# Two-layer adaLN trunk: attention, SSD, LRU branches and routed experts

A Trainium2 kernel in Tile, and a series of changes to it. Each change is traced through the code, then its result is given.

The kernel traces two layers in which normalized, modulated activations feed attention, SSD and LRU branches, followed by an output projection and 16 pairs of routed experts. Weights stream through `Ring`, which prefetches `w` tiles by DMA from the sync queue into a pool of 41 `page` slots; `Pages.live` and `reserve` bound the prefetch. `Job` objects split the `tok`, `feat`, `branch` and `out` weights into high and low F32R parts and run their matmuls into `pm` banks, those of `out` into `pside` banks too, while generator threads in `Side` interleave the branch work through `pside` banks and ten `half` tiles. ScalarE runs activations and copies, VectorE and GpSimd the elementwise work, and `overflow` holds a conditional loop over all 32 experts for tokens beyond `CAP`. Tile's tracking of reads and writes on tiles orders the engines, and slot releases order the reuse of memory.

## The inputs

The reference program's inputs, by name, type and shape:

~~~text
x: float32 [1, 256, 1024]
c: float32 [1, 1024]
positions: int32 [1, 256]
ada_w: float32 [2, 1024, 6144]
ada_b: float32 [2, 6144]
norm1_g: float32 [2, 1024]
norm2_g: float32 [2, 1024]
w_in: float32 [2, 1024, 16416]
ssd_conv_w: float32 [2, 4, 4096]
ssd_conv_b: float32 [2, 4096]
ssd_dt_bias: float32 [2, 32]
ssd_a_log: float32 [2, 32]
ssd_d: float32 [2, 32]
ssd_norm_g: float32 [2, 2048]
lru_conv_w: float32 [2, 4, 1280]
lru_conv_b: float32 [2, 1280]
lru_w_r: float32 [2, 16, 80, 80]
lru_b_r: float32 [2, 1280]
lru_w_i: float32 [2, 16, 80, 80]
lru_b_i: float32 [2, 1280]
lru_lambda: float32 [2, 1280]
w_br_attn: float32 [2, 512, 1024]
w_br_ssd: float32 [2, 2048, 1024]
w_br_lru: float32 [2, 1280, 1024]
w_out: float32 [2, 1024, 1024]
router_wg: float32 [2, 1024, 4]
router_bg: float32 [2, 4]
router_we: float32 [2, 1024, 4, 8]
router_be: float32 [2, 4, 8]
exp_w_gate: float32 [2, 32, 1024, 512]
exp_w_up: float32 [2, 32, 1024, 512]
exp_w_down: float32 [2, 32, 512, 1024]
final_g: float32 [1024]
~~~

## The kernel

This version passes the check below. Parts that the changes do not touch are left out, as marked.

~~~python
import math
from collections import deque
from contextlib import ExitStack, nullcontext
import numpy as np
import concourse.bass as bass
import concourse.tile as tile
from concourse import mybir
F32 = mybir.dt.float32
F32R = mybir.dt.float32r
I32 = mybir.dt.int32
AF = mybir.ActivationFunctionType
OP = mybir.AluOpType
AX = mybir.AxisListType
DEPTH = 2
EPS = 1e-6
NEG = -1e30
CAP = 64
SSD_EVERY = 4
N_PAGES, N_HALF = 41, 10
DENSE, BRANCH, OUT, MOE, MOE_END = (4, 8), (99, 9), (99, 3), (99, 4), (99, 18)
Q0, K0, V0, Z0, X0, DT0, LG0, LX0, MG0 = 0, 1536, 3072, 4608, 6656, 10752, 10784, 12064, 13344
def _chunks():
    ch = []
    def put(kind, i, c0, n=512):
        ch.append((kind, i, [(c0, c0 + n)]))
    b0, c0 = X0 + 2048, X0 + 3072
    for s in range(2):
        put("B", s, b0 + 512 * s)
        put("C", s, c0 + 512 * s)
        put("X", 2 * s, X0 + 1024 * s)
        put("X", 2 * s + 1, X0 + 1024 * s + 512)
    for g in range(3):
        put("v", g, V0 + 512 * g)
    for hp in range(4):
        for kind, base in (("q", Q0), ("k", K0)):
            ch.append((kind, hp, [(base + (8 * g + 2 * hp + j) * 64 + 32 * e, base + (8 * g + 2 * hp + j) * 64 + 32 * e + 32)
                                  for e in range(2) for g in range(3) for j in range(2)]))
    for i in range(4):
        put("z", i, Z0 + 512 * i)
    for n in range(2):
        put("m", (n, 1), MG0 + 1024 + 512 * n)
    put("lx", 0, LX0)
    put("lx", 1, LX0 + 512)
    ch.append(("lxg", 0, [(LX0 + 1024, LX0 + 1280), (LG0, LG0 + 256)]))
    put("lg", 0, LG0 + 256)
    put("lg", 1, LG0 + 768)
    for b in (0, 2):
        for n in range(2):
            put("m", (n, b), MG0 + 1024 * b + 512 * n)
    return ch
CHUNKS = _chunks()
CHUNK_W = [sum(hi - lo for lo, hi in pieces) for _, _, pieces in CHUNKS]
CHUNK_AT = [1024 * sum(CHUNK_W[:i]) for i in range(len(CHUNKS) + 1)]
def _straddles(i):
    return 0 < i < 10 and (128 * i) % 80 != 0
LRU_B = [0]
for _i in range(10):
    LRU_B.append(LRU_B[-1] + (4 if _straddles(_i) else 2))
_COLS = {}
# ... lines 60 to 65 left out
NCOL = _nc
_CONST = {}
def _consts():
    i = np.arange(128)
    parts = []
    def put(name, a):
        off = sum(p.shape[1] for p in parts)
        _CONST[name] = (off, off + a.shape[1])
        parts.append(np.ascontiguousarray(a, dtype=np.float32))
    le = (i[:, None] <= i[None, :]).astype(np.float32)
    put("ident", np.eye(128))
    put("le", le)
    put("ones", np.ones((128, 128)))
    put("le2", le)
    put("gt", 1.0 - le)
    put("sel", i[:, None] % 32 == 0)
    put("fold", i[:, None] % 32 == np.arange(32)[None, :])
    masks = []
    for dil, win in ((1, 128), (4, 512), (16, 2048)):
        m = []
        for q0, nk in ((0, 128), (128, 256)):
            d = (i[:, None] + q0) - np.arange(nk)[None, :]
            m.append(np.where((d >= 0) & (d <= win) & (d % dil == 0), 0.0, NEG))
        masks.append(m)
    for b in range(2):
        put(f"mask{b}", np.concatenate([m[b] for m in masks], axis=1))
    put("freq", np.broadcast_to((np.float32(10000.0) ** (-np.arange(32, dtype=np.float32) / np.float32(32)))[None],
                                (128, 32)))
    put("slot", np.broadcast_to(np.arange(1, CAP + 1, dtype=np.float32)[None], (128, CAP)))
    put("w4", np.broadcast_to(np.arange(4, 0, -1, dtype=np.float32)[None], (128, 4)))
    put("w8", np.broadcast_to(np.arange(8, 0, -1, dtype=np.float32)[None], (128, 8)))
    return np.concatenate(parts, axis=1)
CONSTS = _consts()
def bc(ap, shape):
    return ap.to_broadcast(shape)
class Pages:
    def __init__(self, pool, n):
        self.pool, self.n, self.live, self.on_free = pool, n, 0, None
        self.peak = 0
    def get(self, shape, dtype, name):
        assert self.live < self.n, name
        self.live += 1
        self.peak = max(self.peak, self.live)
        return self.pool.tile(shape, dtype, name=name, tag="page")
    def free(self, n=1):
        self.live -= n
        if self.on_free:
            self.on_free()
class Ring:
    def __init__(self, nc, pages, loads):
        self.nc, self.pages, self.loads = nc, pages, deque(loads)
        self.ready = deque()
        self.reserve = 0
        self.ahead = 8
        pages.on_free = self.pump
        self.on = False
    def start(self):
        self.on = True
        self.pump()
    def pump(self):
        while self.on and self.loads and len(self.ready) < self.ahead and self.pages.live < self.pages.n - self.reserve:
            self.issue()
    def issue(self):
        shape, src = self.loads.popleft()
        t = self.pages.get(shape, F32, "w")
        self.nc.sync.dma_start(t, src)
        self.ready.append(t)
    def take(self):
        if not self.ready:
            self.issue()
        t = self.ready.popleft()
        self.pump()
        return t
class Side:
    def __init__(self):
        self.clock, self.threads = 0, []
    def add(self, gen):
        self.threads.append([self.clock, gen])
    def tick(self, most=3):
        self.clock += 1
        n = 0
        for t in list(self.threads):
            if n >= most:
                break
            if t[0] <= self.clock:
                n += 1
                try:
                    t[0] = self.clock + next(t[1])
                except StopIteration:
                    self.threads.remove(t)
    def drain(self, keep=0):
        while len(self.threads) > keep:
            self.tick(99)
def trunk(tc, a, out, dbg=None):
    nc = tc.nc
    ctx = ExitStack()
    with ctx:
        cpool = ctx.enter_context(tc.tile_pool(name="const", bufs=1))
        small = ctx.enter_context(tc.tile_pool(name="small", bufs=1))
        ppool = ctx.enter_context(tc.tile_pool(name="pages", bufs=N_PAGES))
        psum = ctx.enter_context(tc.tile_pool(name="ps", bufs=1, space=bass.MemoryType.PSUM))
        Trunk(tc, nc, a, out, cpool, small, ppool, psum, dbg).run()
class Trunk:
    def __init__(self, tc, nc, a, out, cpool, small, ppool, psum, dbg):
        self.tc, self.nc, self.a, self.out = tc, nc, a, out
        self.cpool, self.small, self.psum = cpool, small, psum
        self.dbg = dbg
        self.pages = Pages(ppool, N_PAGES)
        self.side = Side()
        self.nmain = 0
        self.nsplit = 0
        self.table_op = None
    def dump(self, name, ap):
        if self.dbg and name in self.dbg:
            self.nc.gpsimd.dma_start(self.dbg[name], ap)
    def const(self, name):
        lo, hi = _CONST[name]
        return self.cn[:, lo:hi]
    def col(self, l, name):
        lo, hi = _COLS[name]
        return self.cols[l][:, lo:hi]
    def k(self, shape, name, bufs=2, dtype=F32):
        return self.small.tile(shape, dtype, name=name, tag=name, bufs=bufs)
    def half(self, shape, name, dtype=F32):
        return self.small.tile(shape, dtype, name=name, tag="half", bufs=N_HALF)
    def warm(self, f, after):
        t = self.k([128, 1], "warm", 1)
        self.act(t, after, f, scale=0.0)
    def pm(self):
        t = self.psum.tile([128, 512], F32, name="pm", tag="pm", bufs=4)
        return t
    def ps(self):
        t = self.psum.tile([128, 512], F32, name="pside", tag="pside", bufs=4)
        return t
    def after(self, ins):
        return self.tc.issue_after(ins) if ins else nullcontext()
    def mm(self, o, l, r, start=True, stop=True):
        return self.nc.tensor.matmul(o, l, r, start=start, stop=stop, skip_group_check=True)
    def mm3(self, o, lh, ll, rh, rl, start, stop):
        self.mm(o, lh, rh, start, False)
        self.mm(o, lh, rl, False, False)
        self.mm(o, ll, rh, False, stop)
    def tr(self, o, i):
        self.nc.tensor.transpose(o, i, self.ident)
    def act(self, o, i, f, **kw):
        if f in (AF.Copy, AF.Identity, AF.Square):
            self.nc.scalar.activation(out=o, in_=i, func=f, **kw)
            return
        with self.after(self.table_op):
            self.table_op = self.nc.scalar.activation(out=o, in_=i, func=f, **kw).ins
    def copy(self, o, i):
        self.nc.scalar.activation(out=o, in_=i, func=AF.Copy)
    def tt(self, o, x, y, op):
        self.nc.vector.tensor_tensor(out=o, in0=x, in1=y, op=op)
    def ts(self, o, x, s1, op0, s2=None, op1=None):
        if op1 is None:
            self.nc.vector.tensor_scalar(o, x, s1, None, op0=op0)
        else:
            self.nc.vector.tensor_scalar(o, x, s1, s2, op0=op0, op1=op1)
    def stt(self, o, x, s, y, op0, op1):
        self.nc.vector.scalar_tensor_tensor(out=o, in0=x, scalar=s, in1=y, op0=op0, op1=op1)
    def rmax(self, o, x):
        self.nc.vector.tensor_reduce(out=o, in_=x, axis=AX.X, op=OP.max)
    def rsum(self, o, x):
        self.nc.vector.tensor_reduce(out=o, in_=x, axis=AX.X, op=OP.add)
    def split_act(self, hi, lo, src, n=None):
        self.copy(hi, src)
        self.tt(lo, src, hi.bitcast(F32), OP.subtract)
    def run(self):
        nc, a = self.nc, self.a
        self.cn = self.cpool.tile([128, CONSTS.shape[1]], F32, name="cn")
        self.cols = [self.cpool.tile([128, NCOL], F32, name=f"cols{l}") for l in range(DEPTH)]
        self.rows = [self.cpool.tile([128, 100], F32, name=f"rows{l}") for l in range(DEPTH)]
        self.x = [self.pages.get([128, 1024], F32, f"x{b}") for b in range(2)]
        cT = self.cpool.tile([128, 8], F32, name="cT")
        pos = self.cpool.tile([128, 2], I32, name="pos")
        nc.scalar.dma_start(cT, a["c"])
        for b in range(2):
            nc.scalar.dma_start(self.x[b], a["x"][b * 128:(b + 1) * 128])
        nc.scalar.dma_start(self.cols[0], a["cols"][0])
        nc.scalar.dma_start(self.cn, a["consts"])
        nc.gpsimd.dma_start(pos, a["positions"])
        nc.gpsimd.dma_start(self.rows[0], a["rows"][0])
        nc.gpsimd.dma_start(self.cols[1], a["cols"][1])
        nc.gpsimd.dma_start(self.rows[1], a["rows"][1])
        self.ident = self.const("ident")
        self.eps = self.cpool.tile([128, 1], F32, name="eps")
        nc.vector.memset(self.eps, EPS)
        self.ler = self.cpool.tile([128, 128], F32R, name="ler")
        self.gtr = self.cpool.tile([128, 128], F32R, name="gtr")
        self.acol = [self.cpool.tile([128, 32], F32, name=f"acol{l}") for l in range(DEPTH)]
        ca = self.k([128, 8], "ca", 1)
        self.act(ca, cT, AF.Silu)
        self.c32 = self.cpool.tile([128, 8, 32], F32, name="c32")
        nc.vector.tensor_copy(self.c32, bc(ca[:, :, None], [128, 8, 32]))
        jobs = self.jobs = [self.layer_jobs(l) for l in range(DEPTH)]
        loads = []
        for l in range(DEPTH):
            for phase in jobs[l]:
                for j in phase:
                    loads += j.loads
            loads += self.expert_loads(l)
        self.ring = Ring(nc, self.pages, loads)
        self.dense_claim()
        self.ring.reserve, self.ring.ahead = 6, 99
        self.ring.start()
        self.pos_in = pos
        for l in range(DEPTH):
            self.layer(l, jobs[l])
        self.final()
    def rope_tables(self, pos):
        nc = self.nc
        pf = self.k([128, 2], "pf", 1)
        nc.vector.tensor_copy(pf, pos)
        self.cos = self.cpool.tile([128, 2, 32], F32, name="cos")
        self.sin = self.cpool.tile([128, 2, 32], F32, name="sin")
        self.nsin = self.cpool.tile([128, 2, 32], F32, name="nsin")
        ang = self.k([128, 2, 32], "ang", 1)
        kk = self.k([128, 2, 32], "angk", 1)
        for b in range(2):
            self.ts(ang[:, b], self.const("freq"), pf[:, b:b + 1], OP.mult)
        big = 12582912.0
        self.ts(kk, ang, 1.0 / (2 * math.pi), OP.mult, big, OP.add)
        self.ts(kk, kk, big, OP.subtract)
        c1 = 6.28125
        c2 = 0.0019350051879882812
        c3 = 2 * math.pi - c1 - c2
        for c in (c1, c2, c3):
            self.stt(ang, kk, -c, ang, OP.mult, OP.add)
        self.ts(ang, ang, math.pi - 1e-6, OP.min, -(math.pi - 1e-6), OP.max)
        self.act(self.sin, ang, AF.Sin)
        self.stt(kk, ang, -1.0, ang, OP.mult, OP.max)
        self.ts(kk, kk, -1.0, OP.mult, math.pi / 2, OP.add)
        self.act(self.cos, kk, AF.Sin)
        self.ts(self.nsin, self.sin, -1.0, OP.mult)
    def ada_job(self, l, n, kind, i):
        return Job(self, "ada", [([128, 2, 512], self.a["ada_w"][l, n, q]) for q in range(4)], (l, n, kind, i))
    def ada_finish(self, job):
        l, n, kind, i = job.arg
        co, sel = self.half([128, 512], "cond"), self.const("sel")
        self.copy(co, job.banks[0])
        p = self.ps()
        if kind == "g":
            if i % 2 == 0:
                g = self.pages.get([128, 1024], F32, "gate")
                src = self.a["ada_b"][l:l + 1, (2 + 3 * (i // 2)) * 1024:(3 + 3 * (i // 2)) * 1024]
                self.nc.gpsimd.dma_start(g, bass.AP(tensor=src.tensor, offset=src.offset, ap=[[0, 128], [1, 1024]]))
                self.gate[l, i // 2] = g
            g = self.gate[l, i // 2]
            self.mm(p, bc(sel, [128, 128]), co)
            o = g[:, (i % 2) * 512:(i % 2) * 512 + 512]
            self.tt(o, p, o, OP.add)
            return
        for t in range(4):
            self.mm(p[:, t:t + 1], co[:, t * 128:(t + 1) * 128], sel)
        o = self.acol[l][:, i:i + 4]
        bias = {0: "bsc1", 8: "bsh1", 16: "bsc2", 24: "bsh2"}[i - i % 8]
        b = self.col(l, bias)[:, i % 8:i % 8 + 4]
        self.tt(o, p[:, 0:4], b, OP.add)
        if i < 8 or 16 <= i < 24:
            g = self.col(l, "n1" if i < 8 else "n2")[:, i % 8:i % 8 + 4]
            self.stt(o, o, 1.0, g, OP.add, OP.mult)
    def rstd(self, o, ss, n):
        self.act(o, ss, AF.Sqrt, scale=1.0 / n, bias=self.eps)
        self.nc.vector.reciprocal(o, o)
    def norm(self, b, junk):
        ss = self.k([128, 2], "ss", 4)
        for n in range(2):
            sl = slice(512 * n, 512 * n + 512)
            self.act(junk[:, sl], self.x[b][:, sl], AF.Square, accum_out=ss[:, n:n + 1])
            if n == 0:
                self.ts(ss[:, 0:1], ss[:, 0:1], 1.0 / 1024, OP.mult, EPS, OP.add)
        r = self.k([128, 1], "rs", 4)
        self.act(r, ss[:, 1:2], AF.Sqrt, scale=1.0 / 1024, bias=ss[:, 0:1])
        self.nc.vector.reciprocal(r, r)
        return r
    def dense_claim(self):
        self.hT, self.hh, self.hl = [[self.pages.get([128, 4, 256], d, n) for h in range(2)]
                                     for n, d in (("hT", F32), ("hh", F32R), ("hl", F32R))]
    def dense_norm(self, l):
        self.dg = []
        for b in range(2):
            d = self.half([128, 128], "dg")
            self.ts(d, self.ident, self.norm(b, self.hh[b].rearrange("p k t -> p (k t)")), OP.mult)
            self.dg.append(d)
    def dense_T(self, l):
        for kp in range(4):
            p = self.ps().rearrange("p (k t) -> p k t", k=2)
            for k in range(2):
                kc = 2 * kp + k
                for b in range(2):
                    self.mm(p[:, k, b * 128:(b + 1) * 128], self.x[b][:, kc * 128:(kc + 1) * 128], self.dg[b])
            h, s = kp // 2, slice(2 * (kp % 2), 2 * (kp % 2) + 2)
            self.modulate(l, 0, kp, p)
            self.split_act(self.hh[h][:, s], self.hl[h][:, s], self.hT[h][:, s])
        self.pages.free(2)
    def modulate(self, l, which, kp, p):
        gs = self.acol[l][:, 16 * which:16 * which + 8]
        sh = self.acol[l][:, 16 * which + 8:16 * which + 16]
        for k in range(2):
            kc = 2 * kp + k
            o = self.hT[kc // 4][:, kc % 4]
            if k:
                self.act(o, p[:, k], AF.Identity, scale=gs[:, kc:kc + 1], bias=sh[:, kc:kc + 1])
            else:
                self.ts(o, p[:, k], gs[:, kc:kc + 1], OP.mult, sh[:, kc:kc + 1], OP.add)
    def x_T(self, kp, xn):
        p = self.ps().rearrange("p (k t) -> p k t", k=2)
        for k in range(2):
            kc = 2 * kp + k
            for b in range(2):
                self.tr(p[:, k, b * 128:(b + 1) * 128], xn[b][:, kc * 128:(kc + 1) * 128])
        return p
    def router_start(self, l):
        gs, sh = self.acol[l][:, 16:24], self.acol[l][:, 24:32]
        wr = self.k([128, 8, 36], "wr", 1)
        self.nc.gpsimd.dma_start(wr, self.a["w_router"][l])
        yield 1
        p = self.ps()
        for kc in range(8):
            self.mm(p[:, 0:36], bc(sh[:, kc:kc + 1], [128, 128]), wr[:, kc], kc == 0, kc == 7)
        self.rbias = self.k([128, 36], "rbias", 1)
        self.tt(self.rbias, p[:, 0:36], self.rows[l][:, 64:100], OP.add)
        self.tt(wr, wr, bc(gs[:, :, None], [128, 8, 36]), OP.mult)
        self.wr = wr
    def logits(self, n):
        if n == 0:
            self.lbank = self.pm()
        for kp in (2 * n, 2 * n + 1):
            p = self.x_T(kp, self.x)
            o = self.hT[kp // 2][:, 2 * (kp % 2):2 * (kp % 2) + 2]
            self.copy(o[:, 0], p[:, 0])
            self.nc.vector.tensor_copy(o[:, 1], p[:, 1])
            for k in range(2):
                kc = 2 * kp + k
                for b in range(2):
                    self.mm(self.lbank[:, b * 36:b * 36 + 36], o[:, k, b * 128:(b + 1) * 128], self.wr[:, kc], kc + b == 0, kc == 7)
    def layer_jobs(self, l):
# ... lines 404 to 413 left out
        for ci, (kind, i, _) in enumerate(CHUNKS):
# ... lines 415 to 419 left out
            if kind == "m":
                n, b = i
                lo, hi = {1: (0, 8), 0: (8, 10), 2: (10, 15)}[b]
                main.append(Job(self, "branch", [([128, 2, 512], a["w_br"][l, n, q]) for q in range(lo, hi)], (l, n, b)))
            if kind == "lg" and i == 1:
                main.append(Job(self, "lru", [([128, LRU_B[2 * q + 2] - LRU_B[2 * q], 128],
                                               a["lru_w"][l][:, LRU_B[2 * q]:LRU_B[2 * q + 2]]) for q in range(5)], (l,)))
            if ci >= 1 and extra:
                main.append(extra.pop(0))
            if kind in ("lx", "lxg", "lg") and gates:
                main.append(gates.pop(0))
        assert not extra and not gates
        loads = []
        for h in range(2):
            for n in range(2):
                loads += [([128, 2, 512], a["w_out"][l, n, 2 * h + q]) for q in range(2)]
        main.append(Job(self, "out", loads, (l,)))
        return [pre, main]
    def layer(self, l, phases):
        self.l = l
        if l == 0:
            self.gate = {}
            self.begin(phases[0])
            self.dense_norm(l)
            self.rope_tables(self.pos_in)
            self.nc.vector.tensor_copy(self.ler, self.const("le"))
            self.nc.vector.tensor_copy(self.gtr, self.const("gt"))
            self.go_on()
        else:
            self.dense_norm(l)
        self.begin(phases[1])
        self.layer_start(l)
        self.ring.ahead, self.ring.reserve = DENSE
        self.dense_T(l)
        self.dump(f"hT{l}", self.hT[0])
        self.go_on()
        self.dump(f"x1_{l}", self.x[0])
        self.moe(l)
        self.dump(f"x2_{l}", self.x[0])
    LEAD = 4
    def begin(self, jobs):
        self.seq = [(j, q) for j in jobs for q in range(len(j.loads))]
        self.split_to = 0
        self.prepare_to(self.LEAD)
    def prepare_to(self, n):
        while self.split_to < min(n, len(self.seq)):
            j, q = self.seq[self.split_to]
            j.prepare(q)
            self.split_to += 1
    def go_on(self):
        pend = None
        for i, (j, q) in enumerate(self.seq):
            if q == 0 and j.kind == "tok" and j.arg[1] == "m" and j.arg[2][1] != 1:
                self.ring.ahead, self.ring.reserve = BRANCH
            if j.kind == "out":
                self.ring.ahead, self.ring.reserve = OUT
                if q == 0:
                    self.xn, self.hT = [[self.pages.get([128, 1024], F32, n).rearrange(r, t=256) for b in range(2)]
                                        for n, r in (("xn", "p (k t) -> p (k t)"), ("hT", "p (k t) -> p k t"))]
            self.prepare_to(i + self.LEAD + 1)
            j.product(q)
            if pend is not None:
                pend.finish()
                pend = None
            if q == len(j.loads) - 1:
                pend = j
            self.side.tick()
        if pend is not None:
            pend.finish()
        self.side.drain()
# ... lines 490 to 506 left out
    def layer_start(self, l):
        self.xbc, self.yT, self.merged, self.rot = {}, {}, {}, {}
        self.lx, self.lg, self.vt = {}, {}, {}
        self.attn_left = 4
        self.ssd_left = 8
        self.dt = None
    def dt_start(self, l, bank):
        t = self.half([128, 256], "dtT")
        self.copy(t, bank[:, 0:256])
        self.side.add(self.dt_part(l, t))
# ... lines 517 to 547 left out
    def chunk_done(self, job):
        l, kind, i = job.arg
        B = job.banks
# ... lines 551 to 593 left out
        elif kind == "m":
# ... lines 595 to 598 left out
            self.sg = sg
    def conv(self, o, src, w, b):
        self.act(o, src, AF.Identity, scale=w[:, 3:4], bias=b)
        for s in (1, 2, 3):
            self.stt(o[:, s:], src[:, :256 - s], w[:, 3 - s:4 - s], o[:, s:], OP.mult, OP.add)
    def rope(self, src, b):
        o = self.half([128, 6, 2, 32], "rot")
        t = self.half([128, 6, 2, 32], "rott")
        s4 = src[:, 0:384].rearrange("p (e h f) -> p e h f", e=2, h=6)
        self.tt(o.rearrange("p h e f -> p e h f"), s4, bc(self.cos[:, b][:, None, None, :], [128, 2, 6, 32]), OP.mult)
        self.tt(t[:, :, 0], s4[:, 1], bc(self.nsin[:, b][:, None, :], [128, 6, 32]), OP.mult)
        self.tt(t[:, :, 1], s4[:, 0], bc(self.sin[:, b][:, None, :], [128, 6, 32]), OP.mult)
        self.tt(o, o, t, OP.add)
        return o
    def attn_pair(self, l, hp):
        T = {}
# ... lines 615 to 649 left out
        P = [[Pa[:, j], Pb[j]] for j in range(2)]
# ... lines 651 to 685 left out
    def ssd_groups(self, l, groups):
        yield 1
        while self.dt is None:
            yield 1
        for g in groups:
            self.ssd_group(l, g)
            yield SSD_EVERY
        self.pages.free(2)
    def ssd_group(self, l, g):
        Bt = self.xbc["B", g // 4][:, g % 4]
        Ct = self.xbc["C", g // 4][:, g % 4]
        X = self.xbc["X", g // 2]
        xo = 2 * (g % 2)
        hs = slice(4 * g, 4 * g + 4)
        le = bc(self.const("le")[:, None, :], [128, 4, 128])
        L = self.pages.get([128, 2, 4, 128], F32, "L")
        for c in range(2):
            R = self.pages.get([128, 2, 4, 128], F32R, "R")
            for i, av in enumerate((self.avh, self.avl)):
                self.tt(R[:, i], bc(av.bitcast(F32)[:, c, hs][:, :, None], [128, 4, 128]), le, OP.mult)
            p = self.ps()
            for i in range(2):
                self.mm(p, self.gtr, R[:, i].rearrange("p h l -> p (h l)"), i == 0, i == 1)
            self.act(L[:, c], p.rearrange("p (h l) -> p h l", h=4), AF.Exp)
            self.pages.free()
        pcb, pxt = self.ps(), self.ps()
        self.mm(pcb[:, 0:256], Bt[:, 0:128], Ct)
        self.mm(pcb[:, 256:384], Bt[:, 128:256], Ct[:, 128:256])
        for c in range(2):
            for j in range(2):
                self.tr(pxt[:, c * 256 + j * 128:c * 256 + j * 128 + 128], X[:, xo + j, c * 128:(c + 1) * 128])
        cb = self.half([128, 3, 128], "cb")
        m3 = self.cn[:, _CONST["le"][0]:_CONST["le2"][1]]
        self.tt(cb.rearrange("p a b -> p (a b)"), pcb[:, 0:384], m3, OP.mult)
        D = self.pages.get([128, 1024], F32, "D")
        xd = D[:, 0:512].rearrange("p (c h d) -> p c h d", c=2, h=4)
        x0 = D[:, 512:768].rearrange("p (h d) -> p h d", h=4)
        E = D[:, 768:1024].rearrange("p (j t) -> p j t", j=2)
        p = self.ps().rearrange("p (j t) -> p j t", j=4)
        for j in range(2):
            for e in range(2):
                h = 4 * g + 2 * j + e
                self.mm(p[64 * e:64 * e + 64, j], bc(self.av[:, 1, h:h + 1], [128, 64]), self.const("le"))
        self.act(E, p[:, 0:2], AF.Exp)
        self.tt(xd, pxt.rearrange("p (c h d) -> p c h d", c=2, h=4), bc(self.dt[:, :, hs][:, :, :, None], [128, 2, 4, 64]), OP.mult)
        self.tt(x0, xd[:, 0], bc(self.dec[:, hs][:, :, None], [128, 4, 64]), OP.mult)
        for c in range(2):
            self.tt(L[:, c], L[:, c], bc(cb[:, 2 * c][:, None, :], [128, 4, 128]), OP.mult)
        pz = self.ps().rearrange("p (j t) -> p j t", j=4)
        for j in range(2):
            self.mm(pz[:, j], x0[:, 2 * j:2 * j + 2].rearrange("p h d -> p (h d)"), cb[:, 1])
        self.tt(E, E, pz[:, 0:2], OP.mult)
        p = self.ps().rearrange("p (j t) -> p j t", j=2)
        for j in range(2):
            for c in range(2):
# ... lines 741 to 749 left out
    def gate_z(self, l, i, z):
# ... lines 751 to 770 left out
        if i == 3:
# ... lines 772 to 777 left out
            self.yT[1] = self.zT
    def third(self, u, name, dtype=F32):
        return self.pages.get([128, 4, 256], dtype, name) if u < 2 else self.half([128, 2, 256], name, dtype)
    def lru_gates(self, l, part, w):
# ... lines 782 to 784 left out
        def x(i):
            return self.lx[i // 4][:, i % 4]
        def done(i):
            p = self.lp.pop(i)
            r, ig = self.lr[i // 4][:, i % 4], self.li[i // 4][:, i % 4]
            self.act(r, p[:, 0], AF.Sigmoid, bias=self.col(l, "lbr")[:, i:i + 1])
            self.act(ig, p[:, 1], AF.Sigmoid, bias=self.col(l, "lbi")[:, i:i + 1])
            self.act(self.lt[i // 4][:, i % 4], r, AF.Tanh, scale=self.k8[:, 0, i:i + 1])
            self.tt(ig, ig, x(i), OP.mult)
# ... lines 794 to 841 left out
    def wait(self, b):
        while b not in self.yT:
            self.side.tick(99)
        return self.yT[b]
    def branch_done(self, job):
        l, n, b = job.arg
        B = job.banks
# ... lines 849 to 860 left out
        if b == 2:
# ... lines 862 to 874 left out
            if n == 1:
                self.warm(AF.Sqrt, mg[:, 1, 0:1])
                self.pages.free(4)
    def out_done(self, job):
        g = self.gate[job.arg[0], 0]
        for n in range(2):
            for b in range(2):
                t = self.half([128, 512], "ot")
                sl = slice(512 * n, 512 * n + 512)
                self.tt(t, job.banks[2 * n + b], g[:, sl], OP.mult)
                self.tt(self.x[b][:, sl], self.x[b][:, sl], t, OP.add)
            self.logits(n)
        self.pages.free(5)
    def expert_loads(self, l):
        a, out = self.a, []
        for i in range(16):
            for w, nq in (("exp_g", 4), ("exp_u", 4), ("exp_d", 4)):
                for q in range(nq):
                    for e in (2 * i, 2 * i + 1):
                        out.append(([128, 2, 512], a[w][l, e, q]))
        return out
    def route(self, l, r):
# ... lines 897 to 913 left out
        def first_max(o, x, mx, wts, r, n):
            t = self.k([128, r, 1], f"rfm{r}", 2)
            self.rmax(mx, x)
            yield
            self.tt(o, x, bc(mx, [128, r, n]), OP.is_equal)
            yield
            self.tt(o, o, bc(wts[:, None, :], [128, r, n]), OP.mult)
            yield
            self.rmax(t, o)
            yield
            self.tt(o, o, bc(t, [128, r, n]), OP.is_equal)
            yield
        def experts():
            yield from first_max(o1, le, m1, self.const("w8"), 8, 8)
            self.stt(lx, o1, -3e38, le, OP.mult, OP.add)
            yield
            yield from first_max(o2, lx, m2, self.const("w8"), 8, 8)
        def groups():
            yield from first_max(oh, gl, m, self.const("w4"), 2, 4)
            self.tt(eg, gl, bc(m, [128, 2, 4]), OP.subtract)
            yield
            self.act(eg, eg, AF.Exp)
            yield
            self.rsum(pg, eg)
            yield
# ... lines 939 to 944 left out
        A = self.k([128, 2, 4, 8], "rA", 1)
# ... lines 946 to 965 left out
        W = self.W = self.k([128, 2, 32], "rW", 1)
# ... lines 967 to 975 left out
        def rest():
            self.stt(self.wo, self.pos, float(CAP) + 0.5, W, OP.is_gt, OP.mult)
            self.rmax(mf, p2[:, 64:96])
            nc.vector.tensor_copy(self.most, mf)
        return rest
    def moe(self, l):
# ... lines 982 to 995 left out
        def gather(i):
            SS = self.half([128, 2, 2, 128], "S")
# ... lines 998 to 1022 left out
        def up_part(i):
            xe, SwT = st[i]
            pb = []
            for w in range(2):
                p = self.pm()
                for q in range(4):
                    wa, wb = ring.take(), ring.take()
                    for k in range(2):
                        kc = 2 * q + k
                        for e, wt in ((0, wa), (1, wb)):
                            self.mm(p[64 * e:64 * e + 64], xe[:, kc, 64 * e:64 * e + 64], wt[:, k], kc == 0, kc == 7)
                    pages.free(2)
                pb.append(p)
            pages.free()
            av = self.half([128, 512], "ea")
            self.act(av, pb[0], AF.Silu)
            self.tt(av, av, pb[1], OP.mult)
            return av
        def turn(av):
            p = self.ps()
            for k in range(4):
                self.tr(p[:, k * 128:(k + 1) * 128], av[:, k * 128:(k + 1) * 128])
            aT = self.half([128, 4, 128], "eaT")
            self.copy(aT.rearrange("p k s -> p (k s)"), p)
            return aT
# ... lines 1048 to 1061 left out
        def combine(i, ye):
            SwT = st[i][1]
            for n in range(2):
                for b in range(2):
                    p = self.ps()
                    sl = slice(512 * n, 512 * n + 512)
                    self.mm(p, SwT[:, b], ye[:, sl])
                    self.tt(self.x[b][:, sl], self.x[b][:, sl], p, OP.add)
            pages.free()
        gather(0)
        ring.ahead, ring.reserve = MOE
        ring.pump()
        rest()
        ye = None
        for i in range(16):
            if i == 13:
                ring.ahead, ring.reserve = MOE_END
            if i == 15:
                self.table_op = None
                self.overflow(l, xn)
                self.table_op = None
            av = up_part(i)
            if i == 15:
                self.warm(AF.Sqrt, av[:, 0:1])
            aT = turn(av)
            if ye is not None:
                combine(i - 1, ye)
            if i + 1 < 16:
                gather(i + 1)
            if i == 14 and l + 1 < DEPTH:
                self.dense_claim()
            ye = down_part(i, aT)
        combine(15, ye)
        pages.free(3)
    def overflow(self, l, xn):
        nc, tc, a = self.nc, self.tc, self.a
        flag = nc.values_load(self.most[0:1, 0:1], min_val=0, max_val=256)
        with tc.If(flag > CAP):
            hT = self.hT = [self.pages.get([128, 4, 256], F32, "hT") for h in range(2)]
            for kp in range(4):
                self.modulate(l, 1, kp, self.x_T(kp, xn))
            with tc.For_i(0, 32, 1) as e:
                self.table_op = None
                pw = {}
                for w in ("exp_g", "exp_u"):
                    pw[w] = [self.pm(), self.pm()]
                    for q in range(4):
                        t = self.pages.pool.tile([128, 2, 512], F32, name="ow", tag="page")
                        nc.sync.dma_start(t, a[w][l, bass.ds(e, 1), q].rearrange("o p k n -> (o p) k n"))
                        for k in range(2):
                            kc = 2 * q + k
                            for b in range(2):
                                self.mm(pw[w][b], hT[kc // 4][:, kc % 4, b * 128:(b + 1) * 128], t[:, k], kc == 0, kc == 7)
                aT = []
                for b in range(2):
                    av = self.half([128, 512], "oa")
                    self.act(av, pw["exp_g"][b], AF.Silu)
                    self.tt(av, av, pw["exp_u"][b], OP.mult)
                    p = self.ps()
                    for k in range(4):
                        self.tr(p[:, k * 128:(k + 1) * 128], av[:, k * 128:(k + 1) * 128])
                    t = self.half([128, 4, 128], "oaT")
                    self.copy(t.rearrange("p k s -> p (k s)"), p)
                    aT.append(t)
                for n in range(2):
                    pd = [self.pm(), self.pm()]
                    for q in range(2):
                        t = self.pages.pool.tile([128, 2, 512], F32, name="ow", tag="page")
                        nc.sync.dma_start(t, a["exp_d"][l, bass.ds(e, 1), 2 * n + q].rearrange("o p k n -> (o p) k n"))
                        for k in range(2):
                            kc = 2 * q + k
                            for b in range(2):
                                self.mm(pd[b], aT[b][:, kc], t[:, k], kc == 0, kc == 3)
                    sl = slice(512 * n, 512 * n + 512)
                    for b in range(2):
                        t = self.half([128, 512], "oy")
                        self.tt(t, pd[b], self.gate[l, 1][:, sl], OP.mult)
                        self.stt(self.x[b][:, sl], t, self.wo[:, b, bass.ds(e, 1)], self.x[b][:, sl], OP.mult, OP.add)
            self.pages.free(2)
    def final(self):
        nc = self.nc
        fg = self.pages.get([128, 1024], F32, "fg")
        src = self.a["final_g"]
        nc.gpsimd.dma_start(fg, bass.AP(tensor=src.tensor, offset=src.offset, ap=[[0, 128], [1, 1024]]))
        for b in range(2):
            o = self.pages.get([128, 1024], F32, "o")
            r = self.norm(b, o)
            self.stt(o, self.x[b], r, fg, OP.mult, OP.mult)
            nc.sync.dma_start(self.out[b * 128:(b + 1) * 128], o)
class Job:
    def __init__(self, T, kind, loads, arg, width=512):
        self.T, self.kind, self.loads, self.arg, self.width = T, kind, loads, arg, width
        self.hl = {}
    def prepare(self, q):
        T = self.T
# ... lines 1157 to 1162 left out
        lo = T.pages.get(shape, F32R, "wl")
        if self.kind == "branch" and self.arg[2] == 1:
            s = T.col(self.arg[0], "sn")
            for k in range(2):
                c = s[:, 2 * q + k:2 * q + k + 1]
                T.act(hi[:, k], w[:, k], AF.Copy, scale=c)
                T.stt(lo[:, k], w[:, k], c, hi[:, k].bitcast(F32), OP.mult, OP.subtract)
        else:
            T.copy(hi, w)
            T.nsplit += 1
            eng = T.nc.gpsimd if T.nsplit % 2 == 0 else T.nc.vector
            eng.tensor_tensor(out=lo, in0=w, in1=hi.bitcast(F32), op=OP.subtract)
        T.pages.free()
        self.hl[q] = (hi, lo)
    def product(self, q):
        T, nq = self.T, len(self.loads)
        if self.kind == "lru":
            T.lru_gates(self.arg[0], q, self.hl.pop(q))
            T.pages.free()
            return
        if self.kind == "ada":
            if q == 0:
                self.banks = [T.pm()]
            p, w = self.banks[0], self.hl[q]
            for k in range(2):
                kc = 2 * q + k
                r, j = divmod(kc, 4)
                T.mm(p[32 * j:32 * j + 32], T.c32[:, kc], w[:, k], r == 0, r == 1)
            T.pages.free()
            return
        if self.kind == "dt":
            p, w = T.ps(), self.hl.pop(q)
            for kc in range(8):
                r, j = divmod(kc, 4)
                for i, h in enumerate((T.hh, T.hl)):
                    T.mm(p[32 * j:32 * j + 32, 0:256], w[:, kc], h[kc // 4][:, kc % 4].bitcast(F32), r + i == 0, r + i == 2)
            T.pages.free()
            T.dt_start(self.arg[0], p)
            return
        hi, lo = self.hl.pop(q)
        if self.kind == "feat":
            if q == 0:
                self.banks = [T.pm(), T.pm()]
            for t in range(4):
                o = self.banks[t // 2][:, (t % 2) * 256:(t % 2) * 256 + 256]
# ... lines 1208 to 1225 left out
        else:
            if q == 0:
                self.banks = [T.pm(), T.pm()]
            for b in range(2):
                bs = slice(b * 128, b * 128 + 128)
                for k in range(2):
# ... lines 1232 to 1234 left out
                    else:
                        yh, yl = T.wait(self.arg[2])
                    T.mm3(self.banks[b][:, 0:self.width], yh[kc // 4][:, kc % 4, bs], yl[kc // 4][:, kc % 4, bs], hi[:, k], lo[:, k],
                          kc == 0, kc == 2 * nq - 1)
        T.pages.free(2)
    def finish(self):
        T = self.T
        if self.kind in ("lru", "dt"):
            return
        {"ada": T.ada_finish, "tok": T.chunk_done, "feat": T.chunk_done, "branch": T.branch_done,
         "out": T.out_done}[self.kind](self)
def _tiles(w, rows, n):
    lead = w.shape[:-2]
    k = len(lead)
    w = w.reshape(lead + (rows // 256, 2, 128, n, 512))
    return np.ascontiguousarray(w.transpose(tuple(range(k)) + (k + 3, k, k + 2, k + 1, k + 4)))
def lay_out(inp):
    L = DEPTH
    f = {k: np.asarray(v) for k, v in inp.items()}
    def cols(v):
        return v.reshape(L, -1, 128).transpose(0, 2, 1)
    cw = f["ssd_conv_w"].reshape(L, 4, 32, 128).transpose(0, 3, 2, 1).reshape(L, 128, 128)
# ... lines 1257 to 1303 left out
def kernel(**inputs):
# ... lines 1305 to 1308 left out
    for name, arr in lay_out(inputs).items():
        arrays[f"in_{name}_dram"] = arr
        args[name] = nc.dram_tensor(f"in_{name}_dram", arr.shape, mybir.dt.from_np(arr.dtype), kind="ExternalInput").ap()
    out = nc.dram_tensor("out_0_dram", (256, 1024), F32, kind="ExternalOutput").ap()
# ... lines 1313 to 1317 left out
~~~

## The check

Each version is built for the chip and then run in the instruction-level simulator with its race detector on. The run must end, and the outputs must be finite and agree with the reference within bounds. A version can fail by a data race (a PSUM bank conflict among them), a semaphore race, a deadlock, NaN or inf, wrong values, a read of memory that it has not written, or a refusal by the build. The simulator fills memory that was never written with NaN and refuses most reads of bytes that still belong to an earlier tile. Tile gives a tile its slot at its first write; tiles of one tag take their slots in the order in which the code first writes them, while other ready work may be reordered; a deadlock over slots is found when the kernel is built.

## Change 1, to the kernel above

~~~diff
--- before.py
+++ after.py
@@ -208,11 +208,7 @@
     def tr(self, o, i):
         self.nc.tensor.transpose(o, i, self.ident)
     def act(self, o, i, f, **kw):
-        if f in (AF.Copy, AF.Identity, AF.Square):
-            self.nc.scalar.activation(out=o, in_=i, func=f, **kw)
-            return
-        with self.after(self.table_op):
-            self.table_op = self.nc.scalar.activation(out=o, in_=i, func=f, **kw).ins
+        self.nc.scalar.activation(out=o, in_=i, func=f, **kw)
     def copy(self, o, i):
         self.nc.scalar.activation(out=o, in_=i, func=AF.Copy)
     def tt(self, o, x, y, op):
~~~

The change makes `act` issue every activation directly, so `self.table_op` is no longer updated and no `issue_after` edge ties one table function to the previous one. Two things are to be checked: whether every activation's operands are ordered by tile dependencies alone, and whether the `page`, `half`, `pm` and `pside` slots still come free in first-write order when activations may be reordered.

Every function now goes through `self.nc.scalar.activation(out=o, in_=i, func=f, **kw)`. The removed edges were NoSync edges from one table function to the next and carried no data. In `norm`, `Sqrt` reads `ss[:, 0:1]`, written by `self.ts`, and `ss[:, 1:2]`, written through `accum_out`; in `up_part`, `Silu` reads `pb[0]` behind its matmuls. Tile records each of these accesses, so they stay ordered. The Trainium skill's page "ScalarE: Activation LUTs" states that the compiler back end puts a table load before every activation that needs one, so another order changes only the number of loads.

No `tile()`, `get` or `free` moves, so the order in which the kernel above was built still fits 41 `page`, 10 `half`, 4 `pm` and 4 `pside` slots, with fewer edges to keep. Take the first instruction of that order not yet issued. Its inputs are complete, and first writes within a tag keep code order, so no later tile holds a slot of its tag. It therefore finds the room that it found there, and no circle can form. `table_op` stays `None`, so no such edge crosses `tc.If` either.

Verdict: it passes the check.

Result: the version passed the check.

## Change 2, on top of change 1

~~~diff
--- before.py
+++ after.py
@@ -1,6 +1,6 @@
 import math
 from collections import deque
-from contextlib import ExitStack, nullcontext
+from contextlib import ExitStack
 import numpy as np
 import concourse.bass as bass
 import concourse.tile as tile
@@ -15,9 +15,9 @@
 EPS = 1e-6
 NEG = -1e30
 CAP = 64
-SSD_EVERY = 4
+SSD_EVERY = 3
 N_PAGES, N_HALF = 41, 10
-DENSE, BRANCH, OUT, MOE, MOE_END = (4, 8), (99, 9), (99, 3), (99, 4), (99, 18)
+DENSE, BRANCH, OUT, MOE, MOE_END = (4, 8), (99, 9), (99, 6), (99, 4), (99, 18)
 Q0, K0, V0, Z0, X0, DT0, LG0, LX0, MG0 = 0, 1536, 3072, 4608, 6656, 10752, 10784, 12064, 13344
 def _chunks():
     ch = []
@@ -174,7 +174,6 @@
         self.side = Side()
         self.nmain = 0
         self.nsplit = 0
-        self.table_op = None
     def dump(self, name, ap):
         if self.dbg and name in self.dbg:
             self.nc.gpsimd.dma_start(self.dbg[name], ap)
@@ -197,10 +196,8 @@
     def ps(self):
         t = self.psum.tile([128, 512], F32, name="pside", tag="pside", bufs=4)
         return t
-    def after(self, ins):
-        return self.tc.issue_after(ins) if ins else nullcontext()
     def mm(self, o, l, r, start=True, stop=True):
-        return self.nc.tensor.matmul(o, l, r, start=start, stop=stop, skip_group_check=True)
+        self.nc.tensor.matmul(o, l, r, start=start, stop=stop, skip_group_check=True)
     def mm3(self, o, lh, ll, rh, rl, start, stop):
         self.mm(o, lh, rh, start, False)
         self.mm(o, lh, rl, False, False)
@@ -342,7 +339,7 @@
         self.dg = []
         for b in range(2):
             d = self.half([128, 128], "dg")
-            self.ts(d, self.ident, self.norm(b, self.hh[b].rearrange("p k t -> p (k t)")), OP.mult)
+            self.ts(d, self.ident, self.norm(b, self.hh[b].bitcast(F32).rearrange("p k t -> p (k t)")), OP.mult)
             self.dg.append(d)
     def dense_T(self, l):
         for kp in range(4):
@@ -1070,12 +1067,13 @@
         rest()
         ye = None
         for i in range(16):
+            if i == 8:
+                ring.reserve = 10
+            if i == 10:
+                self.overflow(l, xn)
+                ring.ahead, ring.reserve = MOE
             if i == 13:
                 ring.ahead, ring.reserve = MOE_END
-            if i == 15:
-                self.table_op = None
-                self.overflow(l, xn)
-                self.table_op = None
             av = up_part(i)
             if i == 15:
                 self.warm(AF.Sqrt, av[:, 0:1])
@@ -1097,7 +1095,6 @@
             for kp in range(4):
                 self.modulate(l, 1, kp, self.x_T(kp, xn))
             with tc.For_i(0, 32, 1) as e:
-                self.table_op = None
                 pw = {}
                 for w in ("exp_g", "exp_u"):
                     pw[w] = [self.pm(), self.pm()]
~~~

The change removes the `table_op` machinery and `mm`'s return value, retunes `SSD_EVERY` and `OUT`, bitcasts `norm`'s scratch, and calls `overflow` at `i == 10` with a reserve of 10 set from `i == 8`. Two things are to be checked: whether the free `page` slots suffice for `overflow`'s `hT` and `ow` tiles, and whether `pages.free(2)` inside `tc.If` issues no load needed unconditionally.

From `i == 8`, `ring.reserve = 10` with `ahead` at 99 makes `pump` fill until `live` reaches 41 - 10 = 31. When `overflow` is traced at `i == 10`, 31 slots are held: two `x`, one gate, two `xn`, `xe`, `ye` and the 24 `w` pages of pair 10. Ten are free. The `tc.If` body writes two `hT` and 8 + 4 = 12 `ow` tiles, and the `ow` tiles come from `self.pages.pool.tile`, which `live` does not count. Tile schedules an `If` as one unit, so fourteen tiles ask for ten slots.

No holder leaves first. `xe` and 16 `w` are read in `up_part(10)`, whose `pm` tiles are first written after the block's; the 8 `exp_d` pages follow its result. `combine(9)`, which ends `ye`, needs a `pside` tile behind the block's. The block itself reads `x`, gate and `xn`. The circle is closed.

At `self.pages.free(2)`, `live` goes 33 to 31, and 31 < 31 is false, so no load enters the `If`.

Verdict: it deadlocks.

Result: the version deadlocked.

~~~text
DeadlockException: Deadlock detected!
Tile hT_8115 (needed by I-8114, BassTileConditionalBlock from kernel.py::1093) is waiting for a slot of tag 'page' of pool 'pages' (bufs=41); only 31 of that tag's slots are held (by gate_5034, w_7939, w_7941, w_7947, w_7949, w_7955, w_7957, w_7963, w_7965, w_7972, w_7974, w_7980, w_7982, w_7988, w_7990, w_7996, w_7998, w_8000, w_8024, w_8077, w_8079, w_8087, w_8089, w_8095, w_8097, x0_72, x1_73, xe_8035, xn_6085, xn_6086, ye_8067), but this control-flow block can't start until as many are free as its body uses.
If the tiles on a line above must be live at the same time, raise bufs= for their tag or give some of them another tag.
  line 1306, in kernel: with tile.TileContext(nc) as tc:
~~~

## Change 3, to the kernel above

~~~diff
--- before.py
+++ after.py
@@ -80,6 +80,8 @@
     put("gt", 1.0 - le)
     put("sel", i[:, None] % 32 == 0)
     put("fold", i[:, None] % 32 == np.arange(32)[None, :])
+    put("freq", np.broadcast_to((np.float32(10000.0) ** (-np.arange(32, dtype=np.float32) / np.float32(32)))[None],
+                                (128, 32)))
     masks = []
     for dil, win in ((1, 128), (4, 512), (16, 2048)):
         m = []
@@ -89,13 +91,12 @@
         masks.append(m)
     for b in range(2):
         put(f"mask{b}", np.concatenate([m[b] for m in masks], axis=1))
-    put("freq", np.broadcast_to((np.float32(10000.0) ** (-np.arange(32, dtype=np.float32) / np.float32(32)))[None],
-                                (128, 32)))
     put("slot", np.broadcast_to(np.arange(1, CAP + 1, dtype=np.float32)[None], (128, CAP)))
     put("w4", np.broadcast_to(np.arange(4, 0, -1, dtype=np.float32)[None], (128, 4)))
     put("w8", np.broadcast_to(np.arange(8, 0, -1, dtype=np.float32)[None], (128, 8)))
     return np.concatenate(parts, axis=1)
 CONSTS = _consts()
+EARLY = _CONST["mask0"][0]
 def bc(ap, shape):
     return ap.to_broadcast(shape)
 class Pages:
@@ -128,7 +129,7 @@
     def issue(self):
         shape, src = self.loads.popleft()
         t = self.pages.get(shape, F32, "w")
-        self.nc.sync.dma_start(t, src)
+        self.last = self.nc.sync.dma_start(t, src).ins
         self.ready.append(t)
     def take(self):
         if not self.ready:
@@ -243,11 +244,9 @@
         for b in range(2):
             nc.scalar.dma_start(self.x[b], a["x"][b * 128:(b + 1) * 128])
         nc.scalar.dma_start(self.cols[0], a["cols"][0])
-        nc.scalar.dma_start(self.cn, a["consts"])
+        nc.scalar.dma_start(self.cn[:, 0:EARLY], a["consts"][:, 0:EARLY])
         nc.gpsimd.dma_start(pos, a["positions"])
         nc.gpsimd.dma_start(self.rows[0], a["rows"][0])
-        nc.gpsimd.dma_start(self.cols[1], a["cols"][1])
-        nc.gpsimd.dma_start(self.rows[1], a["rows"][1])
         self.ident = self.const("ident")
         self.eps = self.cpool.tile([128, 1], F32, name="eps")
         nc.vector.memset(self.eps, EPS)
@@ -316,8 +315,9 @@
             o = g[:, (i % 2) * 512:(i % 2) * 512 + 512]
             self.tt(o, p, o, OP.add)
             return
-        for t in range(4):
-            self.mm(p[:, t:t + 1], co[:, t * 128:(t + 1) * 128], sel)
+        self.nc.vector.transpose(out=co, in_=job.banks[0])
+        for b in range(4):
+            self.mm(p[32 * b:32 * b + 32, 0:4], self.const("fold"), co.rearrange("p (t b r) -> p b t r", t=4, b=4)[:, b, :, 0])
         o = self.acol[l][:, i:i + 4]
         bias = {0: "bsc1", 8: "bsh1", 16: "bsc2", 24: "bsh2"}[i - i % 8]
         b = self.col(l, bias)[:, i % 8:i % 8 + 4]
@@ -348,13 +348,18 @@
             d = self.half([128, 128], "dg")
             self.ts(d, self.ident, self.norm(b, self.hh[b].rearrange("p k t -> p (k t)")), OP.mult)
             self.dg.append(d)
-    def dense_T(self, l):
+    def dense_x(self):
+        banks = []
         for kp in range(4):
             p = self.ps().rearrange("p (k t) -> p k t", k=2)
             for k in range(2):
                 kc = 2 * kp + k
                 for b in range(2):
                     self.mm(p[:, k, b * 128:(b + 1) * 128], self.x[b][:, kc * 128:(kc + 1) * 128], self.dg[b])
+            banks.append(p)
+        return banks
+    def dense_T(self, l, banks):
+        for kp, p in enumerate(banks):
             h, s = kp // 2, slice(2 * (kp % 2), 2 * (kp % 2) + 2)
             self.modulate(l, 0, kp, p)
             self.split_act(self.hh[h][:, s], self.hl[h][:, s], self.hT[h][:, s])
@@ -441,16 +446,18 @@
             self.gate = {}
             self.begin(phases[0])
             self.dense_norm(l)
+            banks = self.dense_x()
             self.rope_tables(self.pos_in)
             self.nc.vector.tensor_copy(self.ler, self.const("le"))
             self.nc.vector.tensor_copy(self.gtr, self.const("gt"))
             self.go_on()
         else:
             self.dense_norm(l)
+            banks = self.dense_x()
         self.begin(phases[1])
         self.layer_start(l)
         self.ring.ahead, self.ring.reserve = DENSE
-        self.dense_T(l)
+        self.dense_T(l, banks)
         self.dump(f"hT{l}", self.hT[0])
         self.go_on()
         self.dump(f"x1_{l}", self.x[0])
@@ -699,6 +706,11 @@
         hs = slice(4 * g, 4 * g + 4)
         le = bc(self.const("le")[:, None, :], [128, 4, 128])
         L = self.pages.get([128, 2, 4, 128], F32, "L")
+        D = self.pages.get([128, 1024], F32, "D")
+        self.nc.vector.memset(L[:, 0, 0, 0:1], 0.0)
+        self.nc.vector.memset(D[:, 0:1], 0.0)
+        cb = self.half([128, 3, 128], "cb")
+        self.nc.vector.memset(cb[:, 0, 0:1], 0.0)
         for c in range(2):
             R = self.pages.get([128, 2, 4, 128], F32R, "R")
             for i, av in enumerate((self.avh, self.avl)):
@@ -714,10 +726,8 @@
         for c in range(2):
             for j in range(2):
                 self.tr(pxt[:, c * 256 + j * 128:c * 256 + j * 128 + 128], X[:, xo + j, c * 128:(c + 1) * 128])
-        cb = self.half([128, 3, 128], "cb")
         m3 = self.cn[:, _CONST["le"][0]:_CONST["le2"][1]]
         self.tt(cb.rearrange("p a b -> p (a b)"), pcb[:, 0:384], m3, OP.mult)
-        D = self.pages.get([128, 1024], F32, "D")
         xd = D[:, 0:512].rearrange("p (c h d) -> p c h d", c=2, h=4)
         x0 = D[:, 512:768].rearrange("p (h d) -> p h d", h=4)
         E = D[:, 768:1024].rearrange("p (j t) -> p j t", j=2)
~~~

The change shortens the initial constant loads, reorders `_consts`, transposes in `ada_finish`, splits `dense_x` from `dense_T`, and claims `D` and `cb` earlier in `ssd_group`. Two things are to be checked: whether all columns of `self.cn`, `self.cols[1]` and `self.rows[1]` that are read have been written, and whether the `pside` slots suffice for `ada_finish` while `dense_x`'s banks await `dense_T`.

`EARLY` is five blocks of 128 columns plus 1 for `sel`, 32 for `fold` and 32 for `freq`: 705. The single load of all of `self.cn` becomes a load of columns 0 to 704, so the 1,228 columns of `mask0`, `mask1`, `slot`, `w4` and `w8` lose their load, and the loads of `self.cols[1]` and `self.rows[1]` are deleted. `experts` reads `w8` and layer 1's `ada_finish` reads `self.col(l, bias)`. This is a fault.

`dense_x` writes four `pside` tiles, which is all of `bufs=4`. Their readers are the `modulate` calls in `dense_T`, traced after the first `self.go_on()`. `modulate` also reads columns 0 to 15 of `self.acol[0]`, so the `ada` jobs that fill them finish inside that `go_on`.

There `ada_finish` takes `p = self.ps()`, a fifth `pside` tile. Its first matmul waits for a bank; the bank waits for `modulate`; `modulate` waits for `acol`; and `self.tt(o, p[:, 0:4], b, OP.add)` writes `acol` from that same `p`. The circle is found at build, before any unwritten column is read.

Verdict: it deadlocks.

Result: the version deadlocked.

~~~text
DeadlockException: Deadlock detected!
Tile wr_12359 (needed by I-12360, InstDMACopy from kernel.py::387) is waiting for a slot of tag 'wr' (without tag= or offset=, a tile's tag is its name) of pool 'small' (bufs=1); all of that tag's slots are held by wr_3462.
Tile pside_237 (needed by I-239, InstMatmult from kernel.py::204) is waiting for a slot of tag 'pside' (without tag= or offset=, a tile's tag is its name) of pool 'ps' (bufs=4); all of that tag's slots are held by pside_171, pside_176, pside_181, pside_186.
If the tiles on a line above must be live at the same time, raise bufs= for their tag or give some of them another tag.
  line 1323, in kernel: with tile.TileContext(nc) as tc:
~~~
